# A change to a kernel

A Trainium2 kernel in raw Bass. Each change is traced through the code before it is run; then its result is given, and at the end why.

## The inputs

From the reference program:

~~~python
D_MODEL = 1024
BATCH = 1
SEQ = 512
DEPTH = 1
D_MIX = D_MODEL
A_WIDTH = D_MIX // 4
A_GROUPS = 4
A_GROUP_DIM = A_WIDTH // A_GROUPS
A_CHUNK = 128
B_WIDTH = D_MIX // 4
B_EXPAND = 64
B_HEADS = B_WIDTH // B_EXPAND
B_KDIM = B_EXPAND
B_VDIM = B_WIDTH // B_HEADS
B_FDIM = B_HEADS * B_KDIM
B_CHUNK = 128
C_WIDTH = D_MIX - A_WIDTH - B_WIDTH
C_HEAD_DIM = 64
C_HEADS = C_WIDTH // C_HEAD_DIM
C_BLOCK = 128
COL_WIDTHS = (A_WIDTH, A_WIDTH, A_WIDTH,
              B_FDIM, B_FDIM, B_WIDTH, B_WIDTH,
              C_WIDTH, C_WIDTH, C_WIDTH, C_WIDTH, C_HEADS)
D_IN = 3 * A_WIDTH + 2 * B_FDIM + 2 * B_WIDTH + 4 * C_WIDTH + C_HEADS
NORM_EPS = 1e-6
F_FLOOR = 1e-30
DEPTH_2 = 2
GRID_W = 64
BLOCK_Q = 128
EPS = 1e-6
N_BRANCH = 4
A_HEADS = 4
A_DH = 128
A_WIDTH_2 = A_HEADS * A_DH
A_CONV = 3
B_HEADS_2 = 8
B_KV = 2
B_DH = 64
B_WIDTH_2 = B_HEADS_2 * B_DH
ROPE_THETA = 10000.0
C_HEADS_2 = 8
C_DH = 64
C_WIDTH_2 = C_HEADS_2 * C_DH
C_WIN_R = 8
C_WIN_C = 16
D_HEADS = 4
def setup_inputs(seed=0):
    out = dict(first_inputs(seed))
    for name, value in second_inputs(seed + 1).items():
        if name != "x":
            out[name + "_2"] = value
    return out
def setup_inputs(seed=0):
    import zlib
    import numpy as np
    out = dict(_drawn_inputs(seed))
    spreads = {}
    factors = {'gmlp_ln_g': 8.0,
     'gmlp_ln_b': 8.0,
     'gmlp_b_s': 2.868,
     'hgrn_onorm_g': 3.458,
     'a_norm_g_2': 6.76,
     'b_qnorm_g_2': 8.0,
     'b_knorm_g_2': 8.0,
     'c_rpb_2': 51.767,
     'd_lambda_k1_2': 3.116,
     'd_subln_g_2': 4.403,
     'norm2_g_2': 2.961,
     'final_g_2': 8.186}
    for name, (base, spread) in spreads.items():
        noise = np.random.default_rng([zlib.crc32(name.encode()), seed]).standard_normal(out[name].shape)
        drawn = base * np.exp(spread * noise) if base else spread * noise
        out[name] = jnp.asarray(drawn.astype(out[name].dtype))
    for name, factor in factors.items():
        out[name] = (out[name] * factor).astype(out[name].dtype)
    return out
~~~

## The kernel

This version passes the check below. Parts that the changes do not touch are left out, as marked.

~~~python
from contextlib import ExitStack
import numpy as np
import concourse.bass as bass
from concourse import mybir
F32 = mybir.dt.float32
F32R = mybir.dt.float32r
BF16 = mybir.dt.bfloat16
U32 = mybir.dt.uint32
ACT = mybir.ActivationFunctionType
ALU = mybir.AluOpType
AX = mybir.AxisListType.X
P = 128
SEQ = 512
NT = SEQ // P
D = 1024
# ... lines 16 to 48 left out
def block1_dense():
    w, o = "w_in", "w_out"
    return {
# ... lines 52 to 54 left out
        "UV": Block("UV", w, 0, KD, 0, 512, "tok"),
        "AZ": Block("AZ", w, 0, KD, 512, 256, "tok"),
# ... lines 57 to 60 left out
        "O0": Block("O0", o, 0, KD, 0, 512, "tok", order=(4, 6, 2, 0)),
# ... lines 62 to 66 left out
def block2_dense(l):
# ... lines 68 to 78 left out
    for f, n in enumerate(FFN_COLS):
# ... lines 80 to 85 left out
ORDER1 = ["BF", "FL", "BI", "CQ", "CK", "CV", "CZ", "UV", "AZ", "O0", "O1"]
# ... lines 87 to 92 left out
ORDER2 = (["AQ", "AG", "BQ", "BKV", "AK", "AV", "G00", "G01", "CQ", "AO", "CK",
           "U00", "U01", "CV", "G10", "G11", "DQ", "U10", "U11", "DK", "G20", "G21", "DV", "U20", "U21", "G30", "G31",
           "U30", "U31", "O0", "O1"] + ffn_order())
# ... lines 96 to 120 left out
def fox_items():
    return [dict(kind="fox", h=h, t=t, comp=0, kmax=(t + 1) * P, head=h, q=(h // 2, h % 2), k=(h // 2, h % 2),
                 v=(h * DH, DH), y=h * DH) for h in range(HEADS) for t in range(NT)]
def gqa_items():
    return [dict(kind="gqa", h=h, t=t, comp=0, kmax=SEQ, head=h, q=(h // 2, h % 2), k=(h // 4, h % 2),
                 v=((h // 4) * DH, DH), y=h * DH) for h in range(HEADS) for t in range(NT)]
def nat_items():
    return [dict(kind="nat", h=h, t=t, comp=0, kmax=SEQ, head=h, q=(h // 2, h % 2), k=(h // 2, h % 2),
                 v=(h * DH, DH), y=h * DH) for h in range(HEADS) for t in range(NT)]
def diff_items():
    return [dict(kind="diff", h=h, t=t, comp=c, kmax=SEQ, head=h, q=((4 * c + h) // 2, h % 2),
# ... lines 132 to 138 left out
def weighs(it):
    return not (it["kind"] == "diff" and it["comp"] == 0)
# ... lines 141 to 156 left out
def build(nc, a, out):
    blocks, units = dense_plan()
    by_name = {}
    for i, b in enumerate(blocks):
        l = 0 if i < len(ORDER1) else 1 + (i - len(ORDER1)) // len(ORDER2)
        by_name[(l, b.name)] = b
    ctx = ExitStack()
    with ctx:
# ... lines 165 to 167 left out
        merged = sb("merged", [P, NT, D])
# ... lines 169 to 236 left out
        xn = merged
# ... lines 238 to 242 left out
        mflat = merged[:, :, :].rearrange("p t d -> p (t d)")
# ... lines 244 to 253 left out
        cube, gelu_tanh = view(set1, 0, (2, SEQ)), view(set1, 1024, (2, SEQ))
        o_flat, o_squared, v_squared = set1[:, 2048:3072], set1[:, 3072:4096], set1[:, 0:1024]
        bank = [ctx.enter_context(nc.psum_tensor(f"bank{i}", [P, SEQ], F32)) for i in range(8)]
# ... lines 257 to 270 left out
        names = """
# ... lines 272 to 277 left out
            tanh_ready ropeq_ready y_ready hid_hi hid_ready
            z_ready ez_ready ln_ready lb_ready d_ready ed_ready lvl_ready lvl_done lvl_used
            ke_ready keT_done keT_read upd_done st_ready ho_done ho_read late gin gsq gin2 sq_taken
            vn_ready mix_done lam_dot lam_exp out_done a_ready y_squared low_zero
        """.split()
        S = {n: ctx.enter_context(nc.semaphore(n)) for n in names}
        landed = [S["landed0"], S["landed1"], S["landed2"]]
        free = [S[f"free{j}"] for j in range(4)]
        block = ctx.enter_context(nc.Block())
        def wsrc(b, k0, kn):
            name, _, l = b.weight.partition(":")
            w = a[name]
            w = w[int(l) if l else 0]
            return w[b.row0 + k0 * P:b.row0 + (k0 + kn) * P, b.col0:b.col0 + b.cols].rearrange(
                "(k p) n -> p k n", p=P)
        def raw_view(u):
            b, k0, kn, _ = units[u]
            return wraw[:, u % RAW_SLOTS, 0:kn * b.cols].rearrange("p (k n) -> p k n", k=kn)
        def w_views(u):
            b, k0, kn, _ = units[u]
            width = P if b.gates else b.cols
            return [w[:, u % W_SLOTS, 0:kn * width].rearrange("p (k n) -> p k n", k=kn) for w in (wH, wL)]
        def gate_parts(u):
            b = units[u][0]
            if b.cols == 8:
# ... lines 303 to 309 stand in the diff
            out = [(gflat[:, 3072:3200], a["causal"]), (gflat[:, 3200:3328], a["anti"]),
                   (nat_mask[:, :], a["nat_mask"]), (rope[:, :, :, :], a["rope"]),
                   (lbt, a["lbT"]), (bf_col[0:8, :], a["fox_bT"]), (bs_t, a["bsT"])]
            out.append((onorm, bcast_rows(a["hgrn_onorm_g"][0], DH)))
            for l in range(DEPTH):
                out += [(g_norm[1 + 2 * l], a["norm1_gT"][l]), (g_norm[2 + 2 * l], a["norm2_gT"][l]),
                        (g_conv[l], a["convT"][l]), (g_bias[l][0:GATE_ROWS, :], a["gate_biasT"][l]),
                        (g_anorm[l], a["a_normT"][l]), (g_sub[l], a["sublnT"][l]),
                        (g_q[l], bcast_rows(a["b_qnorm_g_2"][l], DH)), (g_k[l], bcast_rows(a["b_knorm_g_2"][l], DH))]
                for i, n in enumerate(("d_lambda_q1_2", "d_lambda_k1_2", "d_lambda_q2_2", "d_lambda_k2_2")):
                    out.append((gflat[:, (4 * l + i) * DH:(4 * l + i + 1) * DH], bcast_rows(a[n][l], DH)))
            out.append((view(tflat, 0, (LEVELS + 1, P)), a["level_masks"]))
            return out
        loads = small_loads()
        CONSTS = 16 * len(loads)
        @block.sync
        def _(sp):
            n = Count()
            for t in range(NT):
                sp.dma_start(x[:, t, :], a["x"][0, t * P:(t + 1) * P, :]).then_inc(S[f"x_tile{t}"], 16)
            sp.dma_start(ident[:, :], a["ident"]).then_inc(S["ident_norm"], 16)
            sp.dma_start(g_norm[0], a["norm_gT"]).then_inc(S["ident_norm"], 16)
            def weight(u):
                b, k0, kn, _ = units[u]
                if u >= RAW_SLOTS:
# ... lines 335 to 347 left out
        def _(pool):
# ... lines 349 to 356 left out
            for i, name in enumerate(("gmlp_ln_g", "gmlp_ln_b")):
# ... lines 358 to 360 left out
            pool.wait_ge(S["y_ready"], 1)
            pool.dma_start(yflat[:, 0:D], bcast_rows(a["final_norm_g"], D)).then_inc(S["gp_step"], 16)
            for l in range(DEPTH):
                gqa0 = 32 + 96 * l
                nat0, diff0 = gqa0 + 32, gqa0 + 64
                def zero_halves(after):
                    zeros(by_name[(l + 1, after)])
# ... lines 368 to 385 left out
        def _(pe):
# ... lines 387 to 411 left out
            def dense(l, name, fresh=0, between=None, start=0, stop=None, each=None):
                b = by_name[(l, name)]
                chunk = n.at("tp") - fresh
                for i, (_, kn) in list(enumerate(b.units))[start:stop]:
                    chunk += kn
                    if fresh:
                        pe.wait_ge(S["tp_free"], chunk)
                    for t in range(b.banks):
                        group(b, i, t)
                        if each and (i, t) in each:
                            each[i, t]()
                    if between:
                        between(i)
            def transposes(src, chunks, ready, count, each=0):
                if count:
                    pe.wait_ge(S[ready], n(ready, count))
                for k in chunks if isinstance(chunks, tuple) else range(chunks):
                    if each:
                        pe.wait_ge(S[ready], n(ready, each))
                    i = n("tp") - 1
                    if i >= TR_BANKS:
                        pe.wait_ge(S["tp_free"], i - TR_BANKS + 1)
                    for t in range(NT):
                        mm = pe.transpose(bank[SC + i % TR_BANKS][:, t * P:(t + 1) * P], src[:, t, k * P:(k + 1) * P],
                                          ident[:, :])
                    mm.then_inc(S["tp_done"], 1)
# ... lines 438 to 440 left out
            def softmax(items, v, side):
                i0 = n("items", len(items)) - len(items)
                nth_y = y_numbers(items, n)
                kind = items[0]["kind"]
                biased = kind in ("nat", "diff")
                pe.wait_ge(S["tp_free"], n.at("tp"))
                pe.wait_ge(S["low_zero"], n("low_zero"))
                for s in range(max(len(items) + 3, len(side))):
                    if s < len(items):
# ... lines 450 to 460 left out
                        mm = pe.matmul(dst[:, 0:kmax], q_split[slot][:, tok], k_low[slot][:, 0:kmax], start=False,
                                       stop=kind != "fox")
                        if kind == "fox":
# ... lines 464 to 468 left out
                    if s < len(side) and side[s]:
                        group(*side[s])
                    if 2 <= s < len(items) + 2 and weighs(items[s - 2]):
                        it, y = items[s - 2], nth_y[s - 2]
                        if kind == "diff":
# ... lines 474 to 496 left out
            def mlstm(l, side):
                i0 = 32 * l
                for s in range(36):
# ... lines 500 to 516 left out
                    if s < len(side):
                        group(*side[s])
                    if c >= 1:
                        i, h, back = i0 + s - 4, (c - 1) // 2, (c - 1) % 2
                        pe.wait_ge(S["p_done"], i0 + 4 * c)
                        if s == 4:
                            evacuated(by_name[(l + 1, "AV")])
# ... lines 524 to 538 left out
                        mm = pe.transpose(bank[TP + m // 2][:, (2 * (m % 2) + g) * P:(2 * (m % 2) + g + 1) * P],
                                          ke[:, g, m * P:(m + 1) * P], ident[:, :])
                    mm.then_inc(S["keT_done"], 1)
            def hgrn_updates():
                pe.wait_ge(S["keT_read"], 2)
                for m in range(3):
                    for g in range(2):
                        mm = pe.matmul(bank[SC + m // 2][:, (2 * (m % 2) + g) * P:(2 * (m % 2) + g + 1) * P],
                                       keT[:, m, g, :], vi[:, m, g * P:(g + 1) * P], start=True, stop=True)
                    mm.then_inc(S["upd_done"], 1)
            def hgrn_level(lev):
                def level():
                    if lev == 0:
                        pe.wait_ge(S["st_ready"], 1)
                    if lev < LEVELS:
                        pe.wait_ge(S["lvl_ready"], lev + 1)
                    both = scaled[lev % 2].rearrange("p (g t) -> p g t", g=2)
                    ql, kl = (both, both) if lev < LEVELS else (qs, ks)
                    for h in range(4):
                        if lev:
                            pe.wait_ge(S["lvl_used"], 4 * (lev - 1) + h + 1)
                        r = slice(DH * (h % 2), DH * (h % 2) + DH)
                        for m in range(NT):
                            tok = slice(m * P, (m + 1) * P)
                            mm = pe.matmul(bank[SC + h][:, tok], kl[r, h // 2, tok], ql[r, h // 2, tok], start=True,
# ... lines 564 to 572 stand in the diff
                    dst = [bank[SC + 2 * (m % 2) + h % 2][:, (h // 2) * DH:(h // 2 + 1) * DH] for h in range(4)]
                    for h in range(4):
                        mm = pe.matmul(dst[h], ssc[:, h, m, :], vi[:, m, h * DH:(h + 1) * DH], start=True, stop=m == 0)
                        if m:
                            r = slice(DH * (h % 2), DH * (h % 2) + DH)
                            mm = pe.matmul(dst[h], qe[r, h // 2, tok], states[r, m - 1, h // 2, :],
                                           start=False, stop=True)
                    mm.then_inc(S["ho_done"], 1)
            def gmlp():
                pe.wait_ge(S["vn_ready"], 1)
                pe.wait_ge(S["tp_free"], n.at("tp"))
                for g in range(4):
                    mm = pe.matmul(bank[TP + g // 2][:, (g % 2) * 256:(g % 2) * 256 + 256],
                                   gflat[:, g * P:(g + 1) * P], vv[:, :, g * DH:(g + 1) * DH], start=True, stop=True)
                    mm.then_inc(S["mix_done"], 1)
            pe.wait_ge(S["ident_norm"], 32)
            xn_transposes()
            dense(0, "BF", KD)
            for name in ("FL", "BI", "CQ"):
                dense(0, name)
# ... lines 593 to 600 stand in the diff
            pe.wait_ge(S["ho_read"], 2 * NT)
            softmax(fox_items(), v2, fox_side)
            pe.wait_ge(S["y_done"], n.at("ys"))
            transposes(merged, (4, 5, 6, 7), None, 0)
            transposes(merged, (2, 3), "y_ready", 1)
# ... lines 606 to 614 stand in the diff
                def B(*names):
                    return [by_name[(L, name)] for name in names]
                xn_transposes()
                dense(L, "AQ", KD)
                dense(L, "AG")
                dense(L, "BQ")
                dense(L, "BKV")
                pe.wait_ge(S["rows_ready"], l + 1)
                for t in range(NT):
                    for w, row in enumerate((row_w, row_m)):
                        mm = pe.transpose(bank[TP][:, (2 * t + w) * GATE_ROWS:(2 * t + w + 1) * GATE_ROWS],
                                          row[:, t * P:(t + 1) * P], ident[0:GATE_ROWS, 0:GATE_ROWS])
                mm.then_inc(S["rowt_done"], 1)
                dense(L, "AK")
                def b_transposes(i):
                    if i == 1:
                        pe.wait_ge(S["rowt_read"], l + 1)
                        transposes(qraw, 4, "ropeq_ready", NT)
                    elif i == 2:
                        transposes(kraw, 1, None, 0)
                dense(L, "AV", between=b_transposes)
                pe.wait_ge(S["tp_free"], n.at("tp"))
                mlstm(l, side_groups(B("G00", "G01"), B("CQ")[0]))
                dense(L, "CQ", start=1)
                dense(L, "AO")
                dense(L, "CK", stop=3)
                transposes(ytok, 4, "y_ready", NT)
# ... lines 642 to 664 left out
                transposes(ytok, 4, "y_ready", 0, each=1)
                dense(L, "U30", 4)
                dense(L, "U31")
                transposes(merged, (0, 1, 2, 3), "y_ready", NT)
                transposes(merged, (4, 5, 6, 7), "y_ready", NT)
                dense(L, "O0", KD)
# ... lines 671 to 678 left out
        def _(act):
# ... lines 680 to 702 left out
            def dense(l, name, evac=None, between=None, start=0, stop=None):
                b = by_name[(l, name)]
                for i in list(range(len(b.units)))[start:stop]:
                    split(b.first_unit + i + LOOK)
                    if between:
                        between(i)
                if evac:
                    for t in range(b.banks):
                        ready(b, t)
                        evac(b, t)
# ... lines 713 to 716 left out
            taken = []
            tanh_out = [sbufPT]
            def scratch_free():
                if len(taken) >= 2:
                    b, t = taken[-2]
                    act.wait_ge(free[t], b.nth[t] + 1)
            def tanh_half(b, t, cols):
                scratch_free()
                src = bank[t][:, cols]
                A(tanh_out[0][:, len(taken) % 2, 0:src.shape[1]], src, ACT.Tanh, scale=0.5).then_inc(S["tanh_ready"], 1)
                taken.append((b, t))
# ... lines 728 to 750 left out
            def hi_chunks(chunks, dst, scale):
                for k in chunks if isinstance(chunks, tuple) else range(chunks):
# ... lines 753 to 755 left out
            def gates(side, s):
                if s < len(side) and side[s]:
                    b, i, t = side[s]
# ... lines 759 to 765 left out
            def split_rows(items, g, q, k, blocks=(), after=None):
# ... lines 767 to 775 left out
                ins = A(q_split[g % 2][r, :], q[r, qi, :], ACT.Copy,
                        scale=1.0 if items[0]["kind"] in ("nat", "diff") else SCALE)
# ... lines 778 to 786 left out
            def softmax(items, side, q=None, k=None, extra=None):
                i0 = n("items", len(items)) - len(items)
                nth_y = y_numbers(items, n)
                kind = items[0]["kind"]
                for s in range(max(len(items) + 5, len(side))):
                    if s < len(items):
                        it, i, y = items[s], i0 + s, nth_y[s]
                        act.wait_ge(S["mx_done"], i + 1)
                        kmax, bias = it["kmax"], nm[:, i % 8:i % 8 + 1]
                        if weighs(it):
                            if y >= 3:
                                act.wait_ge(S["pt_done"], y - 2)
                            if y >= 8:
                                act.wait_ge(S["y_done"], y - 7)
                            dst, total = sbufS[:, y % 3, 0:kmax], lsum[:, y % 8:y % 8 + 1]
                        else:
                            j = first_slot(it)
                            if it["h"] >= 2:
                                act.wait_ge(S["y_done"], nth_y[0] + j + 1)
                            dst, total = first_p[:, j, :], lsum0[:, j:j + 1]
                        if kind in ("nat", "diff"):
                            ins = A(dst, dst, ACT.Exp, bias=bias, scale=-1.0, accum_out=total)
                        else:
                            ins = A(dst, bank[SC + i % 2][:, 0:kmax], ACT.Exp, bias=bias, accum_out=total)
                        ins.then_inc(S["ex_done"], 1)
                    if 2 <= s < len(items) + 2 and weighs(items[s - 2]):
                        it, y = items[s - 2], nth_y[s - 2]
                        act.wait_ge(S["pt_done"], y + 1)
                        if y >= 2:
# ... lines 816 to 822 stand in the diff
                        act.wait_ge(S["y_done"], y + 1)
                        c = 4 * it["t"] + it["h"]
                        A(squared[:, c, :], ytok[:, it["t"], it["y"]:it["y"] + P], ACT.Square,
                          accum_out=st32[:, c:c + 1]).then_inc(S["y_squared"], 1)
                    if extra:
                        extra(s)
            rms(lambda t: act.wait_ge(S[f"x_tile{t}"], 16))
            for u in range(LOOK):
                split(u)
            act.wait_ge(S["ident_norm"], 32)
            hi_chunks(KD, hH, lambda k: g_norm[0][:, k:k + 1])
            def lambdas(i):
                if i == 1:
                    act.wait_ge(S["lam_dot"], 1)
                    A(lam_tmp, lam_tmp, ACT.Exp).then_inc(S["lam_exp"], 1)
                    A(lb, lb, ACT.Exp).then_inc(S["lb_ready"], 1)
            def bf_evac(b, t):
                if t < 2:
                    tanh_half(b, t, slice(0, SEQ))
            dense(0, "BF", bf_evac, between=lambdas)
            dense(0, "FL")
            def gate_exp(i):
                if i == 0:
                    act.wait_ge(S["z_ready"], 1)
                    A(gflat[:, 1024:2048], gflat[:, 0:1024], ACT.Exp, scale=-1.0).then_inc(S["ez_ready"], 1)
# ... lines 848 to 859 left out
            dense(0, "CQ", copy_to(lambda t: q2[:, t, :]), between=row_and_gate_logs)
            def level_decays(lev):
                act.wait_ge(S["d_ready"], lev + 2)
                A(decay, decay, ACT.Exp).then_inc(S["ed_ready"], 1)
            def chunk_decays(i):
                if i == 0:
                    act.wait_ge(S["d_ready"], 1)
                    A(qe, bb, ACT.Exp)
                    A(ke, ke, ACT.Exp).then_inc(S["ed_ready"], 1)
                elif i == 2:
                    act.wait_ge(S["keT_done"], 3)
                    A(gflat[:, 1024:1536], bank[TP][:, :], ACT.Copy).then_inc(S["keT_read"], 1)
                    A(gflat[:, 1536:1792], bank[PV][:, 0:256], ACT.Copy).then_inc(S["keT_read"], 1)
                elif i == 3:
                    level_decays(0)
            dense(0, "CK", copy_to(lambda t: k2[:, t, :]), between=chunk_decays)
            dense(0, "CV", copy_to(lambda t: v2[:, t, :]), between=lambda i: level_decays(i + 1))
            dense(0, "CZ", lambda b, t: tanh_half(b, t, slice(0, SEQ)),
                  between=lambda i: level_decays(i + 5) if i + 5 < LEVELS else None)
            dense(0, "UV", stop=1)
            for g in range(2):
                split_rows(fox_items(), g, q2, k2, [by_name[(0, name)] for name in ("CQ", "CK")], by_name[(0, "CK")])
            for m in range(NT):
                act.wait_ge(S["ho_done"], m + 1)
                for half in range(2):
# ... lines 885 to 891 stand in the diff
                A(gelu_tanh[:, len(taken) % 2, :], cube[:, t % 2, :], ACT.Tanh, scale=GELU_C).then_inc(
                    S["tanh_ready"], 1)
# ... lines 894 to 921 stand in the diff
            tanh_out[0] = sbufPT
            hi_chunks((4, 5, 6, 7), hH, lambda k: 0.5)
            hi_chunks((2, 3), hH, lambda k: 0.5)
            def late_chunks(i):
                if i == 2:
                    hi_chunks((0, 1), hH, lambda k: 0.5)
            dense(0, "O0", between=late_chunks)
            dense(0, "O1", between=first_half(by_name[(0, "O0")]))
            rms(after(by_name[(0, "O1")]), (1,))
            for l in range(DEPTH):
                L = l + 1
                def B(*names):
                    return [by_name[(L, name)] for name in names]
                if l == 0:
                    rms(lambda t: act.wait_ge(S["x_ready"], t + 1))
                else:
                    rms(after(by_name[(l, ffn_order()[-1])]), (1,))
                hi_chunks(KD, hH, lambda k: g_norm[1 + 2 * l][:, k:k + 1])
                dense(L, "AQ", copy_to(lambda t: q1[:, t, :]))
                dense(L, "AG")
                def conv_tanh(i):
                    slot = (n("conv_done") - 1) % 2
                    act.wait_ge(S["conv_done"], n.at("conv_done"))
                    A(sbufPT[:, slot, :], sbufS[:, slot, :], ACT.Tanh, scale=0.5).then_inc(S["conv_tanh"], 1)
                def rows_and_conv(i):
# ... lines 947 to 955 left out
                def q_squares(i):
                    if i == 1:
                        act.wait_ge(S["qk_ready"], 9 * l + 5)
                    if i in (1, 3):
                        for t in (i - 1, i):
                            if t >= 2:
                                act.wait_ge(S["sq_taken"], n("sq_taken"))
                            else:
                                act.wait_ge(free[t + 2], by_name[(L, "BQ")].nth[t + 2] + 1)
# ... lines 965 to 967 left out
                def squares(i):
                    if i == 0:
                        act.wait_ge(free[NT - 1], by_name[(L, "BKV")].nth[NT - 1] + 1)
# ... lines 971 to 973 left out
                    elif i == 1:
# ... lines 975 to 977 left out
                def av_between(i):
# ... lines 979 to 985 left out
                    elif i == 2:
# ... lines 987 to 1050 left out
                dense(L, "O0")
                dense(L, "O1", between=first_half(B("O0")[0]))
                rms(after(by_name[(L, "O1")]), (1,))
                hi_chunks(KD, hH, lambda k: g_norm[2 + 2 * l][:, k:k + 1])
                for name in ffn_order():
                    if name[:2] == "FG":
                        dense(L, name, lambda b, t: tanh_half(b, t, slice(0, SEQ)))
                    elif name[:2] == "FU":
# ... lines 1059 to 1065 left out
            rms(after(by_name[(DEPTH, ffn_order()[-1])]), (1,))
        @block.vector
        def _(dve):
# ... lines 1069 to 1097 left out
            def dense(l, name, evac=None, between=None, start=0, stop=None):
                b = by_name[(l, name)]
                for i in list(range(len(b.units)))[start:stop]:
                    split(b.first_unit + i + LOOK)
                    if between:
                        between(i)
                if evac:
                    for t in range(b.banks):
                        ready(b, t)
                        evac(b, t)
# ... lines 1108 to 1133 left out
            def lo_chunks(chunks, hi, lo, scale):
                for k in chunks if isinstance(chunks, tuple) else range(chunks):
# ... lines 1136 to 1141 left out
            tanh_out = [sbufPT]
            def silu(dst, src, b, t):
                dve.wait_ge(S["tanh_ready"], n("tanh_ready"))
                slot = tanhs[0] % 2
                tanhs[0] += 1
                V.scalar_tensor_tensor(out=dst, in0=tanh_out[0][:, slot, 0:src.shape[1]], scalar=1.0, in1=src,
                                       op0=ALU.add, op1=ALU.mult).then_inc(free[t], 1)
# ... lines 1149 to 1166 left out
            def split_rows(items, g, q, k):
                (qi, half), (ki, _) = row_groups(items)[g]
                r, other = slice(DH * half, DH * half + DH), slice(DH * (1 - half), DH * (1 - half) + DH)
                dve.wait_ge(S["hi_done"], n("hi_done"))
                if items[0]["kind"] in ("gqa", "fox"):
                    ins = V.scalar_tensor_tensor(out=q_split[g % 2][other, :], in0=q[r, qi, :], scalar=SCALE,
                                                 in1=q_split[g % 2][r, :].bitcast(F32), op0=ALU.mult, op1=ALU.subtract)
                else:
                    ins = V.tensor_tensor(q_split[g % 2][other, :], q[r, qi, :], q_split[g % 2][r, :].bitcast(F32),
                                          ALU.subtract)
                if not keeps_k(items, g):
                    ins = V.tensor_tensor(k_low[g % 2][r, :], k[r, ki, :], k_twice[g % 2][r, :].bitcast(F32),
                                          ALU.subtract)
                ins.then_inc(S["split_done"], 1)
            def first_rows(items, q, k):
                def between(i):
                    if i >= 2:
                        split_rows(items, i - 2, q, k)
                return between
            def nat_table(h, half):
                if half == 0:
                    dve.wait_ge(S[f"tab_dma{h % 2}"], n(f"tab{h % 2}", 32))
                part = tab[:, h % 2, :].rearrange("p (e k) -> p e k", e=14)[:, 7 * half:7 * half + 7, :]
                then(V.scalar_tensor_tensor(out=part, in0=part, scalar=1.0 / SCALE,
                                            in1=nat_mask[:, :].unsqueeze(1).to_broadcast([P, 7, DH]),
                                            op0=ALU.mult, op1=ALU.add))
            def softmax(l, items, side, q=None, k=None, extra=None):
                i0 = n("items", len(items)) - len(items)
# ... lines 1195 to 1201 stand in the diff
                        j = first_slot(it)
                        total = lsum0[:, j:j + 1] if it["comp"] else lsum[:, y % 8:y % 8 + 1]
                        src = bank[PV][:, 0:w]
                        dve.wait_ge(S["pv_done"], y + 1)
                        then(V.reciprocal(r, total))
                        if kind == "fox":
                            dst = merged[:, it["t"], SEQ + it["y"]:SEQ + it["y"] + w]
                            V.scalar_tensor_tensor(out=dst, in0=src, scalar=r, in1=dst, op0=ALU.mult,
                                                   op1=ALU.mult).then_inc(S["y_done"], 1)
                        else:
                            dst = ytok[:, it["t"], it["y"]:it["y"] + w]
                            V.tensor_scalar(dst, src, r, None, ALU.mult).then_inc(S["y_done"], 1)
                    if s < len(items):
                        it, i, y = items[s], i0 + s, nth_y[s]
                        kmax, lowest = it["kmax"], nm[:, i % 8:i % 8 + 1]
                        if kind == "diff" and it["comp"] == 0 and it["t"] == 0:
                            dve.wait_ge(S[f"tab_dma{it['h'] % 2}"], n(f"tab{it['h'] % 2}", 16))
                        if i >= 8:
                            dve.wait_ge(S["ex_done"], i - 7)
                        dve.wait_ge(S["sc_done"], i + 1)
                        if kind in ("nat", "diff"):
                            if weighs(it):
                                if y >= 3:
                                    dve.wait_ge(S["pt_done"], y - 2)
                                biased = sbufS[:, y % 3, :]
# ... lines 1227 to 1250 left out
                    if kind == "nat" and s % NT == 3 and s + 1 < len(items):
# ... lines 1252 to 1255 left out
                    if s < len(side) and side[s] and side[s][2] == 1:
                        b, u, _ = side[s]
                        split(b.first_unit + u + LOOK)
            def merge(l, br, half):
                gate = by_name[(l, f"G{br}{half}")]
                def evac(b, t):
                    evacuated(gate, t)
                    cols = slice(half * SEQ, (half + 1) * SEQ)
                    if br == 0:
                        V.scalar_tensor_tensor(out=merged[:, t, cols], in0=gbuf[:, t, cols], scalar=1.0,
# ... lines 1266 to 1270 left out
                    add = V.tensor_tensor(merged[:, t, cols], merged[:, t, cols], sbufS[:, t % 2, :], ALU.add)
                    if br == 3:
                        add.then_inc(S["y_ready"], 1)
# ... lines 1274 to 1282 left out
            def constants_part(i):
# ... lines 1284 to 1297 left out
                elif i == 2:
# ... lines 1299 to 1310 left out
            def bf_evac(b, t):
                if t < 2:
                    silu(qs[:, t, :], bank[t][:, :], b, t)
# ... lines 1314 to 1317 left out
            for t in range(4):
                evacuated(by_name[(0, "BF")], t)
# ... lines 1320 to 1329 left out
            def forget_gates(i):
# ... lines 1331 to 1334 left out
                elif i == 2:
                    then(V.reciprocal(gflat[:, 512:1024], gflat[:, 512:1024]))
                elif i == 3:
# ... lines 1338 to 1342 left out
            dense(0, "BI", lambda b, t: silu(merged[:, t, 256:512], bank[t][:, 256:512], b, t), between=forget_gates)
            b8 = bflat.rearrange("p (c t) -> p c t", t=P)
            def summed_gates(i):
# ... lines 1346 to 1356 left out
                elif i == 1:
# ... lines 1358 to 1364 left out
                elif i == 2:
# ... lines 1366 to 1373 left out
                elif i == 3:
# ... lines 1375 to 1414 left out
            def chunk_decays(i):
                if i == 0:
                    V.memset(yflat, 0.0)
                elif i == 1:
# ... lines 1419 to 1422 left out
                elif i == 2:
                    level_logs(0)
                elif i == 3:
# ... lines 1426 to 1430 left out
                if lev + 1 < LEVELS:
                    level_logs(lev + 1)
                for h in range(4):
                    dve.wait_ge(S["lvl_done"], 4 * lev + h + 1)
                    if lev:
                        dve.wait_ge(S["lvl_used"], 4 * (lev - 1) + h + 1)
                    V.copy_predicated(ssc[:, h, :, :], masks[:, lev, :].bitcast(U32).unsqueeze(1).to_broadcast([P, NT, P]),
                                      bank[SC + h][:, :].rearrange("p (n t) -> p n t", n=NT)).then_inc(
                        S["lvl_used"], 1)
                if lev + 1 < LEVELS:
                    level_products(lev + 1)
            dense(0, "CV", between=hgrn_level)
            dense(0, "CZ", lambda b, t: silu(merged[:, t, 512:1024], bank[t][:, :], b, t),
                  between=lambda i: hgrn_level(4 + i))
            dense(0, "UV", stop=1)
            for g in range(2):
                split_rows(fox_items(), g, q2, k2)
            tanh_out[0] = gelu_tanh
            v_f = set1[:, 5120:6144]
            def gelu(t):
                dve.wait_ge(S["tanh_ready"], n("tanh_ready"))
                slot = tanhs[0] % 2
                tanhs[0] += 1
                V.scalar_tensor_tensor(out=uu[:, t, :], in0=gelu_tanh[:, slot, 0:256], scalar=1.0,
                                       in1=bank[t][:, 0:256], op0=ALU.add, op1=ALU.mult)
# ... lines 1456 to 1506 stand in the diff
            tanh_out[0] = sbufPT
            lo_chunks((4, 5, 6, 7), hH, hL, lambda k: 0.5)
            lo_chunks((2, 3), hH, hL, lambda k: 0.5)
            def gated_part(i):
                if i == 1:
                    for t in range(NT):
                        evacuated(by_name[(0, "AZ")], t)
                    dve.wait_ge(S["mix_done"], 4)
                    for g in range(4):
                        tmp = view(sflat, 256 * g, (NT, DH))
                        then(V.scalar_tensor_tensor(
                            out=tmp, in0=bank[TP + g // 2][:, (g % 2) * 256:(g % 2) * 256 + 256].rearrange(
                                "p (n d) -> p n d", n=NT), scalar=bs_t[:, g:g + 1], in1=uu[:, :, g * DH:(g + 1) * DH],
                            op0=ALU.add, op1=ALU.mult))
                        dst = merged[:, :, g * DH:(g + 1) * DH]
                        ins = V.scalar_tensor_tensor(out=dst, in0=tmp, scalar=0.5, in1=dst, op0=ALU.mult, op1=ALU.mult)
                    ins.then_inc(S["y_ready"], 1)
                elif i == 2:
                    lo_chunks((0, 1), hH, hL, lambda k: 0.5)
            dense(0, "O0", residual(0), between=gated_part)
            dense(0, "O1", residual(1, True))
            def to_x(sem):
                def dst(t, r):
                    V.scalar_tensor_tensor(out=x[:, t, :], in0=x[:, t, :], scalar=r, in1=yflat[:, 0:D], op0=ALU.mult,
# ... lines 1531 to 1535 left out
            for l in range(DEPTH):
                L = l + 1
                def B(*names):
                    return [by_name[(L, name)] for name in names]
# ... lines 1540 to 1560 left out
                def gate_rows(stage):
# ... lines 1562 to 1567 left out
                    elif stage == 1:
# ... lines 1569 to 1571 left out
                    elif stage == 2:
                        then(V.tensor_tensor(row_w, row_i, row_b, ALU.subtract))
                    elif stage == 3:
# ... lines 1575 to 1577 left out
                    elif stage == 4:
                        V.tensor_tensor(row_m, row_b, row_f, ALU.add)
                        then(V.tensor_scalar(row_nm[0:GATE_ROWS, :], row_f, -1.0, None, ALU.mult))
                    elif stage == 5:
# ... lines 1582 to 1585 left out
                def conv(c):
                    dst, name, h = heads[c]
                    evacuated(by_name[(L, name)], h)
# ... lines 1589 to 1718 left out
                def ln_scales(i):
# ... lines 1720 to 1724 left out
                    elif i == 2:
# ... lines 1726 to 1729 left out
                def ao_evac(b, t):
                    silu(ytok[:, t, :], ytok[:, t, :], b, t)
                    evacuated(b, t)
                    z, _, r = per_group(ytok[:, t, :], ytok[:, t, :], st32b[:, 4 * t:4 * t + 4], 4)
                    V.tensor_tensor(z, z, r, ALU.mult).then_inc(S["y_ready"], 1)
# ... lines 1735 to 1767 left out
                for h in range(4):
                    z = ytok[:, :, h * P:(h + 1) * P]
                    r = st32b[:, 0:16].rearrange("p (t h) -> p t h", h=4)[:, :, h:h + 1].to_broadcast([P, NT, P])
                    V.tensor_tensor(z, z, r, ALU.mult).then_inc(S["y_ready"], 1)
# ... lines 1772 to 1775 left out
                dense(L, "O0", residual(0))
# ... lines 1777 to 1779 left out
                for name in ffn_order():
                    if name[:2] == "FG":
                        dense(L, name, lambda b, t: silu(ytok[:, t, :], bank[t][:, :], b, t))
                    elif name[:2] == "FU":
# ... lines 1784 to 1856 left out
def kernel(**inputs):
# ... lines 1858 to 1861 left out
    for name, v in laid_out(inputs).items():
        arrays[f"in_{name}_dram"] = v
        aps[name] = nc.dram_tensor(f"in_{name}_dram", v.shape, mybir.dt.from_np(v.dtype), kind="ExternalInput").ap()
    out = nc.dram_tensor("out_0_dram", (1, SEQ, D), F32, kind="ExternalOutput").ap()
# ... lines 1866 to 1868 left out
~~~

## The check

Each version is built for the chip and then run in the instruction-level simulator with its race detector on. The run must end, and the outputs must be finite and agree with the reference within bounds. A version can fail by a data race, a semaphore race, a deadlock, NaN or inf, wrong values, a read of memory that it has not written, or a refusal by the build. The simulator fills memory that was never written with NaN and refuses most reads of bytes that still belong to an earlier tile.

## Change 1, to the kernel above

~~~diff
--- before.py
+++ after.py
@@ -303,7 +303,9 @@
                 return [(0, 8, 0)]
             return [(0, 4, 0), (64, 4, 4), (32, 4, 8), (96, 4, 12)]
         fox_side = side_groups([by_name[(0, "UV")], by_name[(0, "AZ")]], done=1, idle=FOX_IDLE)
-        uv_end = max(s for s, g in enumerate(fox_side) if g and g[0].name == "UV")
+        uv_last, az_last = ([s for s, g in enumerate(fox_side) if g and g[0].name == name and g[1] == 3]
+                            for name in ("UV", "AZ"))
+        uv_end = uv_last[-1]
         def bcast_rows(name_ap, n):
             return bass.AP(tensor=name_ap.tensor, offset=name_ap.offset, ap=[[0, P], [1, n]])
         def small_loads():
@@ -564,9 +566,9 @@
                                            stop=True)
                         mm.then_inc(S["lvl_done"], 1)
                 return level
-            def hgrn_out():
+            def hgrn_out(*chunks):
                 pe.wait_ge(S["lvl_used"], 4 * (LEVELS + 1))
-                for m in range(NT):
+                for m in chunks:
                     if m >= 2:
                         pe.wait_ge(S["ho_read"], 2 * (m - 1))
                     tok = slice(m * P, (m + 1) * P)
@@ -593,8 +595,7 @@
             dense(0, "CK", each={(1, 3): hgrn_keys, (3, 1): hgrn_updates})
             dense(0, "CV", each={(i, 1): hgrn_level(i) for i in range(4)})
             dense(0, "CZ", each={(i, 1): hgrn_level(4 + i) for i in range(4)})
-            dense(0, "UV", stop=1)
-            hgrn_out()
+            dense(0, "UV", stop=1, each={(0, 0): lambda: hgrn_out(0, 1), (0, 2): lambda: hgrn_out(2, 3)})
             for name in ("CQ", "CK", "CV"):
                 evacuated(by_name[(0, name)])
             pe.wait_ge(S["masks_ready"], 1)
@@ -606,9 +607,7 @@
             def gated_part(i):
                 if i == 0:
                     gmlp()
-                elif i == 2:
-                    transposes(merged, (0, 1), "y_ready", 1)
-            dense(0, "O0", 6, gated_part)
+            dense(0, "O0", 6, gated_part, each={(2, 1): lambda: transposes(merged, (0, 1), "y_ready", 1)})
             dense(0, "O1")
             for l in range(DEPTH):
                 L = l + 1
@@ -816,7 +815,7 @@
                             act.wait_ge(S["pv_done"], y - 1)
                         A(sbufPT[:, y % 2, 0:it["kmax"]], bank[TP][:, 0:it["kmax"]], ACT.Copy).then_inc(S["ptev"], 1)
                     gates(side, s)
-                    if s % NT == 1 and NT < s < len(items) - NT:
+                    if s % NT == (0 if kind in ("fox", "diff") else 1) and NT <= s < len(items) - NT:
                         split_rows(items, s // NT + 1, q, k)
                     if kind == "diff" and 5 <= s < len(items) + 5 and weighs(items[s - 5]):
                         it, y = items[s - 5], nth_y[s - 5]
@@ -885,7 +884,7 @@
                     A(o_flat[:, m * 256:(m + 1) * 256].rearrange("p (g h d) -> p g h d", g=2, h=2)[:, :, half, :],
                       bank[SC + 2 * (m % 2) + half][:, 0:2 * DH].rearrange("p (g d) -> p g d", g=2),
                       ACT.Copy).then_inc(S["ho_read"], 1)
-            tanh_out[0] = gelu_tanh
+            tanh_out[0], tanh0 = gelu_tanh, len(taken)
             def gelu(b, t):
                 act.wait_ge(S["gin2"], n("gin2"))
                 scratch_free()
@@ -894,28 +893,26 @@
                 taken.append((b, t))
             def gated_mlp(s):
                 b, i, t = fox_side[s] if s < len(fox_side) and fox_side[s] else (by_name[(0, "UV")], -1, NT)
+                if s - 2 in uv_last:
+                    gelu(by_name[(0, "UV")], uv_last.index(s - 2))
                 if b.name == "UV" and i == 3:
                     ready(b, t)
                     if t >= 2:
-                        act.wait_ge(S["tanh_ready"], len(taken))
+                        act.wait_ge(S["tanh_ready"], tanh0 + t - 1)
                     else:
                         scratch_free()
                     A(cube[:, t % 2, :], bank[t][:, :], ACT.Square).then_inc(S["gsq"], 1)
-                    if t:
-                        gelu(b, t - 1)
-                if s == uv_end + 1:
-                    gelu(by_name[(0, "UV")], NT - 1)
                 if b.name == "AZ" and i == 3:
                     ready(b, t)
                     tanh_half(b, t, slice(0, 256))
                 if s == 1:
                     act.wait_ge(S["ho_read"], 2 * NT)
                     A(o_squared, o_flat, ACT.Square).then_inc(S["sq_ready"], 1)
-                elif s == uv_end + 4:
+                elif s == uv_end + 5:
                     act.wait_ge(S["ms_ready"], n("ms_ready", 2))
                     A(v_squared, vv, ACT.Square).then_inc(S["sq_ready"], 1)
                     n("sq_ready", 2)
-                elif s == uv_end + 6:
+                elif s == uv_end + 8:
                     act.wait_ge(S["ms_ready"], n("ms_ready"))
                     A(st32, st32, ACT.Sqrt).then_inc(S["sd_ready"], 1)
             softmax(fox_items(), fox_side, q2, k2, gated_mlp)
@@ -1195,7 +1192,7 @@
                 nth_y = y_numbers(items, n)
                 a0 = n.at("a_ready")
                 kind = items[0]["kind"]
-                for s in range(max(len(items) + 4, len(side))):
+                for s in range(max(len(items) + 4, len(side) + 1)):
                     if 4 <= s < len(items) + 4 and weighs(items[s - 4]):
                         it, y = items[s - 4], nth_y[s - 4]
                         w, r = it["v"][1], rs[:, y % 4:y % 4 + 1]
@@ -1456,51 +1453,50 @@
                 V.scalar_tensor_tensor(out=vv[:, t, :], in0=gelu_tanh[:, slot, 256:512], scalar=1.0,
                                        in1=bank[t][:, 256:512], op0=ALU.add, op1=ALU.mult).then_inc(free[t], 1)
             def gated_mlp(s):
-                b, i, t = fox_side[s] if s < len(fox_side) and fox_side[s] else (by_name[(0, "UV")], -1, NT)
                 v_g, _, mean = per_group(v_f, v_f, st32c[:, 0:16], 16)
                 o_g, _, r_g = per_group(o_flat, o_flat, st32b[:, 0:16], 16)
-                if b.name == "UV" and i == 3:
+                if s - 1 in uv_last:
+                    t = uv_last.index(s - 1)
                     dve.wait_ge(S["gsq"], n("gsq"))
                     then(V.tensor_scalar(cube[:, t % 2, :], cube[:, t % 2, :], GELU_A, 1.0, ALU.mult, ALU.add))
                     V.tensor_tensor(cube[:, t % 2, :], cube[:, t % 2, :], bank[t][:, :], ALU.mult).then_inc(S["gin2"], 1)
-                    if t:
-                        gelu(t - 1)
-                if b.name == "AZ" and i == 3:
-                    silu(merged[:, t, 0:256], bank[t][:, 0:256], b, t)
-                if s == 2:
+                if s - 3 in uv_last:
+                    gelu(uv_last.index(s - 3))
+                if s - 1 in az_last:
+                    t = az_last.index(s - 1)
+                    silu(merged[:, t, 0:256], bank[t][:, 0:256], by_name[(0, "AZ")], t)
+                if s == 3:
                     dve.wait_ge(S["sq_ready"], n("sq_ready"))
                     group_sums(st32[:, 0:16], o_squared, 16)
                     V.tensor_scalar(st32[:, 0:16], st32[:, 0:16], 1.0 / DH, EPS, ALU.mult, ALU.add).then_inc(
                         S["ms_ready"], 1)
-                elif s == uv_end + 1:
-                    gelu(NT - 1)
-                elif s == uv_end + 3:
+                elif s == uv_end + 4:
                     for t in range(NT):
                         evacuated(by_name[(0, "UV")], t)
                     group_sums(st32c[:, 0:16], v_f, 16)
                     then(V.tensor_scalar(st32c[:, 0:16], st32c[:, 0:16], 1.0 / DH, None, ALU.mult))
                     V.tensor_tensor(v_g, v_g, mean, ALU.subtract).then_inc(S["ms_ready"], 1)
-                elif s == uv_end + 5:
+                elif s == uv_end + 7:
                     dve.wait_ge(S["sq_ready"], n("sq_ready"))
                     group_sums(st32[:, 16:32], v_squared, 16)
                     V.tensor_scalar(st32[:, 16:32], st32[:, 16:32], 1.0 / DH, 4 * EPS, ALU.mult, ALU.add).then_inc(
                         S["ms_ready"], 1)
-                elif s == uv_end + 7:
+                elif s == uv_end + 10:
                     dve.wait_ge(S["sd_ready"], n("sd_ready"))
                     then(V.reciprocal(st32b, st32))
                     then(V.tensor_tensor(v_g, v_g, st32b[:, 16:32].unsqueeze(2).to_broadcast([P, 16, DH]), ALU.mult))
-                elif s == uv_end + 8:
+                elif s == uv_end + 11:
                     dve.wait_ge(S["gp_step"], 16 * 4)
                     then(V.tensor_tensor(gflat[:, 0:512], gflat[:, 0:512], gflat[:, 1024:1536], ALU.mult))
                     then(V.tensor_tensor(vv, vv, gflat[:, 512:768].unsqueeze(1).to_broadcast([P, NT, 256]), ALU.mult))
-                elif s == uv_end + 9:
+                elif s == uv_end + 12:
                     V.tensor_tensor(vv, vv, gflat[:, 768:1024].unsqueeze(1).to_broadcast([P, NT, 256]),
                                     ALU.add).then_inc(S["vn_ready"], 1)
-                elif s == uv_end + 10:
+                elif s == uv_end + 13:
                     then(V.tensor_tensor(o_g, o_g, r_g, ALU.mult))
-                elif s == uv_end + 11:
+                elif s == uv_end + 14:
                     then(V.tensor_tensor(o_g, o_g, onorm.unsqueeze(1).to_broadcast([P, 16, DH]), ALU.mult))
-                elif s == uv_end + 12:
+                elif s == uv_end + 15:
                     V.tensor_tensor(merged[:, :, 256:512], merged[:, :, 256:512],
                                     o_flat.rearrange("p (t d) -> p t d", t=NT), ALU.mult).then_inc(S["y_ready"], 1)
             softmax(0, fox_items(), fox_side, q2, k2, gated_mlp)
~~~

### Trace

1. Hunks in diff order.
- Setup: new lists `uv_last` and `az_last` hold the side steps of the i==3 groups of UV and AZ; `uv_end = uv_last[-1]`.
- PE: `hgrn_out(*chunks)` is issued inside UV unit 0, with chunks 0,1 after group t=0 and chunks 2,3 after t=2. It touches banks SC..SC+3, `lvl_used`, `ho_read` and `ho_done`.
- PE O0: transposes of merged chunks 0,1 move from after unit 2 to after its group t=1 (`y_ready`, `tp_done`).
- ACT softmax: for fox and diff, `split_rows` moves from s%4==1 to s%4==0 (`q_split`, `k_twice`).
- ACT `gated_mlp`: gelu tanh at uv_last[t]+2, a new `tanh0` wait value, later norm steps (`cube`, `gelu_tanh`, `gsq`, `gin2`, `tanh_ready`).
- DVE softmax: the loop bound becomes len(side)+1.
- DVE `gated_mlp`: polynomial at +1, gelu at +3, AZ silu at +1, norm steps moved to uv_end+4..+15.

2. The lists. AZ's dense has four two-chunk units of four groups, and UV has units 1..3 left because of `done=1`. `uv_last` gets four ascending steps for t=0..3, and so does `az_last`. Without idles, UV takes steps 0..11, so `uv_last` = 8,9,10,11 and `uv_end` = 11; AZ takes 12..27 and `az_last` = 24..27. Idles only push these later.

3. `hgrn_out`. Does chunk 0 overwrite level scores still being read? It waits `lvl_used` 4*(LEVELS+1), reached when DVE has finished `hgrn_level(7)` in CZ's between calls, before CZ is evacuated. UV group 0 already needs bank 0 from that evacuation. Chunk 0 writes SC and SC+1, chunk 1 writes SC+2 and SC+3, chunk 2 waits `ho_read` 2 and chunk 3 waits `ho_read` 4. ACT increments twice per chunk after `ho_done` m+1, so the bank reuse is ordered, and UV itself uses banks 0..3. `hgrn_out(2,3)` runs after `hgrn_out(0,1)`, so the `ho_done` counts rise in chunk order.

4. Can the early `ho_read` wait lock PE? ACT reaches the reads after `dense(0,"UV",stop=1)`, which splits unit first+LOOK, and two `split_rows` that wait for CQ and CK evacuation. Those evacuations precede CZ in program order. A cycle would need `split` of that unit to require completion of UV unit 0 itself. The body of `split` and the values of LOOK and W_SLOTS are left out. If the slot needed is an earlier unit's, it closes; the printed lines show no cycle.

5. O0. The transposes at (2,1) wait the second `y_ready`, produced by DVE `gated_part(1)` after `mix_done` 4, and PE issued gmlp after unit 0. Unit 2 (chunks 2,3) has its fresh wait `tp_free` at tp-6+6 already satisfied, because `chunk` is computed at entry. Unit 3 waits two more, which are the two new transposes, now issued earlier. ACT and DVE reach chunks 0,1 in between(2), whose splits ask at most for work PE can finish without them. The order of `n("tp")` and `n("y_ready")` calls is unchanged.

6. `split_rows` one step earlier. At s=4 it builds g=2 into slot 0, last read by PE for items 0..3. The same ACT step first issues the exp of item 4 behind `mx_done` 5. DVE produces that only after `sc_done` 5, so all group-0 matmuls are complete. Old steps 5,9..25 gave g=2..7; the new 4,8..24 give g=2..7 with `NT <= s`, so no group is lost. At s=24 g=7 replaces g=5, whose items 20..23 precede item 24. DVE waits `hi_done`, and ACT's sequence of increments is preserved. In diff, `mx_done` is waited the same way.

7. The UV pipeline without idles.
- s=8: ACT squares bank 0 into cube[0].
- s=9: DVE waits `gsq` 1, forms cube[0] and increments `gin2`; ACT squares t=1 into cube[1].
- s=10: ACT runs gelu(0) first, then for t=2 waits `tanh_ready` tanh0+1, exactly gelu(0)'s completion, before overwriting cube[0].
- s=11: DVE gelu(0) frees bank 0; ACT gelu(1), then t=3 waits tanh0+2.
- s=12: ACT gelu(2). `scratch_free` waits UV bank 0's free, given at DVE step 11.
- s=13: ACT gelu(3), freed by gelu(1) at DVE step 12.
- s=14: DVE gelu(3).
With idles, uv_last[t-2]+2 ≤ uv_last[t] still holds, and the gelu is placed before the square, so the wait value is reached.

8. Does a wait between engines loop? ACT step s waits DVE steps ≤ s-1 for `gin2`, and DVE step s waits ACT steps ≤ s-1 for `gsq` and the tanh. PE puts AZ group t at step ≥ uv_end+1+t and needs the free from DVE step uv_last[t]+3 ≤ uv_end+t. That DVE step needs PE only up to the same step, with `pv_done` for item s-4 from step s-1. No cycle is formed.

9. PSUM. ACT reads bank t at its square and DVE reads it only after `gsq`. Without idles, at s=11 ACT reads bank 3 while DVE reads banks 2 and 0. The Trainium skill's PSUM page makes two engines in one bank and quadrant an error even for reads; here the banks are distinct or semaphore-ordered. AZ silu follows `tanh_ready`.

10. Norm chain. DVE s==3 waits for the square issued at ACT s=1. At uv_end+4 DVE waits all four UV frees, then gives the second `ms_ready`. ACT +5 waits 2 and writes `v_squared` = set1[0:1024], aliasing `cube`; the last cube reader, gelu(3)'s tanh, completed before DVE's gelu freed the bank. DVE +7 waits `sq_ready`, ACT +8 waits `ms_ready`, DVE +10 waits `sd_ready`: each pair points backward.

11. Are the last steps reached? `uv_end+15` must lie in the loop. AZ's 16 groups follow `uv_end`, so len(side) ≥ uv_end+17. The last AZ silu is at len(side), which the new bound includes. Tanh order is four gelus, then four AZ halves from ≥ uv_end+13, on both engines, so slots match. In the other softmax calls the extra pass meets guarded conditions in the printed lines.

12. Weighing. Arithmetic is unchanged, so values should hold. The riskiest new access is ACT's overwrite of cube[0] at t=2, closed by `act.wait_ge(S["tanh_ready"], tanh0 + t - 1)` with gelu issued first. The remaining doubt is the left-out `split` in step 4, which could only turn this into a hang. The forecast is a pass.

Verdict before the run: it passes the check (chance of passing: 82 in 100).

### Result

The version passed the check. It also gave the right result on a Trainium2 chip.

## Why change 1 passed

A near version deadlocked:

~~~text
DeadlockException: Deadlock detected!
simulate(): machine quiescent with 18 timeline(s) still parked — deadlock:
  Core 0: ACT waits for an instruction of its own.
  Core 0: ACT is stuck at I-15932 (Activation, kernel.py:902): tanh_ready (Sem158) is 11 and must be >= 12.
~~~

From that version to this one:

~~~diff
--- before.py
+++ after.py
@@ -894,4 +894,6 @@
             def gated_mlp(s):
                 b, i, t = fox_side[s] if s < len(fox_side) and fox_side[s] else (by_name[(0, "UV")], -1, NT)
+                if s - 2 in uv_last:
+                    gelu(by_name[(0, "UV")], uv_last.index(s - 2))
                 if b.name == "UV" and i == 3:
                     ready(b, t)
@@ -901,6 +903,4 @@
                         scratch_free()
                     A(cube[:, t % 2, :], bank[t][:, :], ACT.Square).then_inc(S["gsq"], 1)
-                if s - 2 in uv_last:
-                    gelu(by_name[(0, "UV")], uv_last.index(s - 2))
                 if b.name == "AZ" and i == 3:
                     ready(b, t)
~~~

The risky place is ACT's reuse of `cube`, which alternates two slots. The square for t >= 2 overwrites the slot of t-2. It first executes `act.wait_ge(S["tanh_ready"], tanh0 + t - 1)`, which only the tanh of gelu(t-2) on the same engine can meet. That gelu is issued at step `uv_last[t-2] + 2`, and this can be the very step of the square for t, as it is when the four groups stand in consecutive steps. An in-order engine cannot satisfy its own wait from behind it, so `if s - 2 in uv_last:` must stand above the square.

The near version had it below. Its message says that ACT waits for an instruction of its own, with `tanh_ready` at 11 and 12 needed. The printed silu calls give 2 for BF, 4 for BI and 4 for CZ, so `tanh0` is likely 10. The stuck wait is then likely that of t=3, with gelu(1) behind it and gelu(0) already issued.

In the passing order gelu(t-2) needs only `gin2` from the DVE step before, and `scratch_free` needs a bank freed by an earlier DVE step. DVE gives `gin2` at `s - 1 in uv_last` and frees the bank at `s - 3 in uv_last`. The rule comes from the code and the message.

The trace in hindsight. The forecast was right. Step 7 decided it: gelu is placed before the square, so `tanh0 + t - 1` is reached; step 8 shows that the waits between ACT and DVE point backward.

One reason in step 5 is false: "already satisfied, because `chunk` is computed at entry". Computing it early satisfies nothing. The wait before unit 2 asks for the full count of tp at entry, and `gmlp()` after unit 0 has already waited for `n.at("tp")`.

Step 2 rested on left-out unit sizes and on FOX_IDLE, step 4 on the body of `split`. The pass settles the hang left open in steps 4 and 12, in the simulator and in the chip run.

To carry over. When a software pipeline on one in-order engine is shifted by a step, check the step where a producer and the wait that needs it meet: the producer must be issued above the wait.
